# A change to a kernel

A Trainium2 kernel in raw Bass. Each change is traced through the code before it is run; then its result is given, and at the end why.

## The inputs

From the reference program:

~~~python
D_MODEL = 1024
BATCH = 1
SEQ = 256
DEPTH = 1
DEC_BATCH = 8
DEC_SEQ = 1
PAST_LEN = 2048
PAGE_SIZE = 128
N_BRANCH = 4
BR_WIDTH = D_MODEL // 2
N_GROUPS = 4
GROUP_CH = BR_WIDTH // N_GROUPS
CHUNK = 128
CONV_B_WIDTH = 3
POOL_WINDOWS = (2, 4, 8, 16)
POOL_STATE = max(POOL_WINDOWS) - 1
CONF_WIDTH = 31
N_EXPERTS = 64
TOP_K = 8
N_EXPERT_GROUPS = 8
TOPK_GROUPS = 4
D_EXPERT = D_MODEL // 4
D_SHARED = D_EXPERT
ROUTED_SCALE = 2.5
EPS = 1e-6
A_COLS = 2 * BR_WIDTH
B_COLS = 3 * BR_WIDTH
C_COLS = BR_WIDTH
D_COLS = 2 * BR_WIDTH
G_COLS = N_BRANCH * D_MODEL
IN_COLS = A_COLS + B_COLS + C_COLS + D_COLS + G_COLS
IN_SPLITS = (A_COLS, A_COLS + B_COLS, A_COLS + B_COLS + C_COLS, A_COLS + B_COLS + C_COLS + D_COLS)
kernel_name = "hybrid_gated_conv_pool_chunkmlp_moe_decoder_step"
~~~

The reference program's inputs, by name, type and shape:

~~~text
x_prompt: float32 [1, 256, 1024]
x_sample: float32 [8, 1, 1024]
state_conv: float32 [1, 8, 2, 512]
state_pool: float32 [1, 8, 15, 512]
state_conf: float32 [1, 8, 30, 512]
c_prompt: float32 [1, 1024]
c_sample: float32 [8, 1024]
ada_w: float32 [1, 1024, 6144]
ada_b: float32 [1, 6144]
norm1_g: float32 [1, 1024]
norm2_g: float32 [1, 1024]
w_in: float32 [1, 1024, 8192]
sgu_ln_g: float32 [1, 512]
sgu_ln_b: float32 [1, 512]
sgu_w: float32 [1, 4, 128, 128]
sgu_b: float32 [1, 4, 128]
conv_w: float32 [1, 3, 512]
pool_w: float32 [1, 4, 128, 128]
pool_scale: float32 [1, 512]
conf_w: float32 [1, 31, 512]
conf_b: float32 [1, 512]
conf_ln_g: float32 [1, 512]
conf_ln_b: float32 [1, 512]
w_branch: float32 [1, 4, 512, 1024]
w_out: float32 [1, 1024, 1024]
router_w: float32 [1, 1024, 64]
router_bias: float32 [1, 64]
e_gate: float32 [1, 64, 1024, 256]
e_up: float32 [1, 64, 1024, 256]
e_down: float32 [1, 64, 256, 1024]
s_gate: float32 [1, 1024, 256]
s_up: float32 [1, 1024, 256]
s_down: float32 [1, 256, 1024]
final_g: float32 [1024]
~~~

## The kernel

This version passes the check below. Parts that the changes do not touch are left out, as marked.

~~~python
from contextlib import ExitStack
import numpy as np
import concourse.bass as bass
from concourse import mybir
F32 = mybir.dt.float32
F32R = mybir.dt.float32r
I32 = mybir.dt.int32
BF16 = mybir.dt.bfloat16
ALU = mybir.AluOpType
ACT = mybir.ActivationFunctionType
AX = mybir.AxisListType
P = 128
D = 1024
KT = D // P
BR = D // 2
CT = BR // P
SEQ = 256
NS = 8
TOK = SEQ + NS
TILES = [(0, P), (P, P), (2 * P, NS)]
NC_ROWS = NS + 1
HC, HP, HF = 2, 15, 30
NE = 64
NG = 8
TOPG = 4
FE = D // 4
EPS = 1e-6
ROUTED_SCALE = 2.5
BLK = 512
UNIT = BLK // 2
ADA_TILE = 32
ADA_COLS = BLK // 4
# ... lines 33 to 41 left out
SPLIT_AT = {u: i for i, u in enumerate(SPLIT)}
FIRST_UNIT = SPLIT[0]
K_HALVES = SPLIT[0:2]
FIRST_BRANCH = SPLIT_AT["win", 8 + 2 * BR_ORDER[0], 0]
PER_BRANCH = 6
AHEAD = 4
# ... lines 48 to 54 stand in the diff
def jobs_of_mixer():
    out = ["cT", ("ada_first", 0)] + [("hT", m) for m in range(KT // 2)] + ["hT_samples", "prow0", ("modT", 0)]
    for kind, j in BLOCKS:
# ... lines 58 to 66 left out
        elif kind == "win":
# ... lines 68 to 73 left out
        elif kind == "br":
# ... lines 75 to 99 left out
CAP = P
ROUNDS = -(-TOK // CAP)
UNROLL = 4
NPARAM = 8
HALF = CAP // 2
QUARTER = CAP // 4
# ... lines 106 to 110 left out
ROWS_OF_JOB = (CAP, QUARTER, HALF, QUARTER)
ROWS_OF_LIGHT_JOB = (QUARTER, HALF, QUARTER, HALF)
ROWS_OF_FIRST_JOB = (CAP, CAP, QUARTER, HALF)
# ... lines 114 to 116 left out
LAST = NE // UNROLL - 1
LOOP_FROM = LIGHT_FIRST + 2
LAST_FULL = LIGHT_FIRST + FULL_GROUPS
LOOP_TO = LAST - 2
SHARED_IN = {1: (0,), 2: (1,)}
SUM_BANKS = (5, 6, 0, 5, 6, 0, 5, 0)
SHEETS = 2 * LAST + 3
# ... lines 124 to 129 stand in the diff
def bass_decoder_step(nc, x_prompt, x_sample, state_conv, state_pool, state_conf, c_prompt, c_sample,
                      ada_w, ada_b, norm1_g, norm2_g, w_in, sgu_ln_g, sgu_ln_b, sgu_w, sgu_b,
                      conv_w, pool_w, pool_scale, conf_w, conf_b, conf_ln_g, conf_ln_b,
                      w_branch, w_out, router_w, router_bias, e_gate, e_up, e_down,
                      s_gate, s_up, s_down, final_g,
                      y_prompt, y_sample, conv_p, pool_p, conf_p, conv_s, pool_s, conf_s, chunk_v_s,
                      h_table, y_even, y_odd):
    with ExitStack() as ctx:
# ... lines 138 to 149 left out
        psum = ctx.enter_context(nc.psum_tensor("psum", [P, NBANK, 512], F32))
# ... lines 151 to 172 left out
        x_sb = sb("x_sb", [P, 3, D])
        xn = sb_twin("xn", [P, 3, D])
        hT = sb_twin("hT", [P, KT, TOK])
        mod_room = sb_twin("mod_room", [P, 4 * D])
        mod = mod_room[0:NC_ROWS, :]
        bc = sb_twin("bc", [P, 4, D])
# ... lines 179 to 202 left out
        ident = sb("ident", [P, P])
# ... lines 204 to 209 left out
        st = sb("st", [P, 3, 8])
# ... lines 211 to 227 left out
        epsc = sb("epsc", [P, 1])
# ... lines 229 to 235 left out
        zeros = sb("zeros", [P, P])
# ... lines 237 to 249 left out
        y_rows = mT[:, :, :].rearrange("p k t -> p (k t)")[:, 0:2 * D].rearrange("p (b d) -> p b d", b=2)
# ... lines 251 to 262 left out
        accT = in_mid(KT * TOK).rearrange("p (c t) -> p c t", c=KT)
# ... lines 264 to 268 left out
        xnf = xn[:, :, :].rearrange("p t d -> p (t d)")
# ... lines 270 to 277 left out
        m_samples = poolH.rearrange("p c s h -> p (c s h)")[:, 0:KT * (SAMPLE_TILE + NS)].rearrange("p (k m) -> p k m", k=KT)
# ... lines 279 to 282 left out
        to_token = hTf[:, 1536:1536 + 2 * TOK].rearrange("p (a t) -> p a t", a=2)
# ... lines 284 to 286 left out
        rest = slot_gate[:, :, 0, :]
        sh_silu = mTf[:, 0:2 * TOK].rearrange("p (j t) -> p j t", j=2)
# ... lines 289 to 295 stand in the diff
        bank_free = [sem(f"bank_free{b}") for b in range(NBANK)]
        ring_full = [sem(f"ring_full{s}") for s in range(RING)]
        ada_full = [sem(f"ada_full{s}") for s in range(KT)]
        names = """cnt_ready ld_c ya_ready v_stored row_out rows_spread sh_load ld_mod2 consts tables_zero x2_sq
                   sh_down_load h2_stored up_done down_done x_xt x_w tokens_in to_token_ready bank3_copied bank4_gated sum_full sum_taken token_taken acc_gated last_sum x_fin x_gated x_added
# ... lines 301 to 307 stand in the diff
                   v_std y_hi_ready dn_ready yd_ready mrg_ready m_hi_ready
                   silu_ready x_silu fin_red fin_sq dve_chain slab_used first_half_used first_mod_ready sg_used  xgt_act xgt_dve actT_ready sort_in sort_rank job_ready ld_prow x_shift""".split()
        S = {n: sem(n) for n in names}
# ... lines 311 to 324 left out
        def rows_of(i, t, n, a, b):
            return mod[0:n, i * D + a:i * D + b] if t == 2 else bc[0:n, i, a:b]
# ... lines 327 to 329 left out
        def unit_source(kind, j, h):
            if kind == "br":
                return w_branch[0, j, :, h * BLK:(h + 1) * BLK].rearrange("(k p) n -> p k n", p=P)
# ... lines 333 to 366 left out
        def rows_used(i, j):
            if isinstance(i, int) and i == 0:
                return ROWS_OF_FIRST_JOB[j]
            if last_group(i):
                return QUARTER
            return (ROWS_OF_LIGHT_JOB if light_group(i) else ROWS_OF_JOB)[j]
# ... lines 373 to 392 left out
        def rows_at(i, j):
            at = place_of(i, j)[1]
            return slice(at, at + rows_used(i, j))
# ... lines 396 to 399 left out
        def next_sheet(i, j):
            if j == UNROLL - 1:
                return None if isinstance(i, int) and i == LAST else (i + 1, 0)
# ... lines 403 to 419 left out
        def slots_of(i, j):
            return max(rows_used(i, j), HALF)
        gate_v = e_gate[0].rearrange("e (p k) f -> e p (k f)", k=KT)
# ... lines 423 to 428 stand in the diff
        def extra_passes(eng, longest, step, prepare=None, finish=None):
            with eng.If(longest > CAP):
# ... lines 431 to 439 left out
        def _(sp):
            sp.dma_start(crow[0:NS], c_sample).then_inc(S["ld_c"], 16)
            sp.dma_start(crow[NS:NC_ROWS], c_prompt).then_inc(S["ld_c"], 16)
            def load(dst, src, name):
                sp.dma_start(dst, src).then_inc(S[name], 16)
            def load_ada(j):
                src = ada_w[0, :, j * BLK:(j + 1) * BLK].rearrange("(k p) n -> p k n", p=P)
# ... lines 447 to 496 left out
            for t0, p, a in ((0, P, 2), (SEQ, NS, 1)):
                sp.dma_start(y_odd[t0:t0 + p * a].rearrange("(p a) (b c) -> p (a b) c", p=p, c=P),
                             zeros[0:p, :].unsqueeze(1).to_broadcast([p, a * KT, P])).then_inc(S["tables_zero"], 16)
# ... lines 500 to 544 left out
            def extra(r, job, n):
                sp.wait_ge(S["x_xt"], n + 1)
                e = sp.value_load(order_i[0:1, bass.ds(job, 1)], min_val=0, max_val=NE - 1)
                for at, view in ((0, gate_v), (2048, up_v), (4096, down_v)):
# ... lines 549 to 564 stand in the diff
            def link(ins):
                n_chain[0] += 1
                ins.then_inc(S["pool_chain"], 1)
                pool.wait_ge(S["pool_chain"], n_chain[0])
            g = nc.gpsimd
            link(g.memset(ident[:], 0.0))
            g.affine_select(out=ident[:], in_=ident[:], compare_op=ALU.not_equal, fill=1.0, base=0,
                            pattern=[[-1, P]], channel_multiplier=1).then_inc(S["consts"], 1)
            g.memset(xn[:, 2, :], 0.0)
            g.memset(zeros[:], 0.0)
# ... lines 575 to 619 left out
            def spread(i):
# ... lines 621 to 623 left out
                if i == 2:
                    pool.wait_ge(S["g2_rows"], 1)
                if i in (1, 3):
                    pool.wait_ge(S["st_stored"], 6 * 16)
                g.dma_start(h_table[i:i + 1], mod[NS:NC_ROWS, i * D:(i + 1) * D]).then_inc(S["row_out"], 16)
                pool.wait_ge(S["row_out"], 16 * (i + 1))
                need(pool, S["rows_spread"], 16 * i)
                g.dma_start(bc[:, i, :], h_table[i:i + 1, :].to_broadcast([P, D])).then_inc(S["rows_spread"], 16)
# ... lines 632 to 634 left out
            for m, t in enumerate(MIX_ORDER):
                t0, n = TILES[t]
                pool.wait_ge(S["h2_ready"], m + 1)
                g.dma_start(h_table[t0:t0 + n], xn[0:n, t, :]).then_inc(S["h2_stored"], 16)
# ... lines 639 to 658 left out
            g.dma_start(fing, final_g.rearrange("(a d) -> a d", a=1).to_broadcast([P, D])).then_inc(S["ld_fin"], 16)
# ... lines 660 to 662 left out
            for i in range(LOOP_FROM):
                body(i)
            with pool.Fori(LOOP_FROM, LOOP_TO) as i:
# ... lines 666 to 671 stand in the diff
                g.indirect_dma_start(out=xg[0], out_offset=None, in_=h_table,
                                     in_offset=bass.IndirectOffsetOnAxis(ap=idx[:, 0, 0:1].bitcast(mybir.dt.uint32), axis=0),
                                     bounds_check=last_token, oob_is_err=False).then_inc(S["x_gat"], 16)
                pool.wait_ge(S["x_y"], n + 1)
                pool.sem_inc(S["dma_may_go"], 1)
                g.indirect_dma_start(out=y_odd, out_offset=bass.IndirectOffsetOnAxis(ap=idx[:, 0, 0:1].bitcast(mybir.dt.uint32), axis=0),
                                     in_=y_rows[:, 0, :], in_offset=None,
# ... lines 679 to 685 left out
        def _(pe):
            mm = nc.tensor.matmul
# ... lines 688 to 750 left out
            pe.wait_ge(S["x_norm"], 3)
# ... lines 752 to 765 left out
            def first_columns(half, cs, ks):
# ... lines 767 to 771 left out
                for k in ks:
                    pe.wait_ge(S["h_split"], CT * half + k + 1)
# ... lines 774 to 828 left out
            pe.wait_ge(S["v_ready"], 1)
            pe.wait_ge(S["ws_ready"], 1)
# ... lines 831 to 836 left out
            pe.wait_ge(S["ld_param"], NPARAM * 16)
            pe.wait_ge(S["pooled_ready"], CT)
# ... lines 839 to 841 left out
            for n, k in enumerate(BR_ORDER):
                if n == 3:
                    pe.wait_ge(S["dconv_ready"], 1)
# ... lines 845 to 849 left out
                if n == 3:
                    pe.wait_ge(S["sq_ready"], 1)
# ... lines 852 to 869 left out
            def turn_h(t):
                t0, n = TILES[t]
# ... lines 872 to 877 left out
            def mix(t, j, h, ks):
                t0, n = TILES[t]
# ... lines 880 to 908 left out
            def logits(out, t, ks):
                t0, n = TILES[t]
# ... lines 911 to 1042 left out
            def down(i, j):
# ... lines 1044 to 1048 left out
                if in_last:
                    pe.wait_ge(S["ys_act"], 2 * UNROLL * LAST + j)
                    pe.wait_ge(S["ys_dve"], 2 * UNROLL * LAST + j)
                else:
                    need(pe, S["ys_dve"], 2 * e - 1)
                if rows_used(i, j) == QUARTER:
                    for f in range(2):
                        for q in range(4):
                            if f == 0 and q == 2 and not in_last:
                                need(pe, S["ys_dve"], 2 * e)
                            last = mm(psum[q * QUARTER:(q + 1) * QUARTER, 3 + q // 2, 0:FE], a[:, f, 0:QUARTER], w[:, f, q * FE:(q + 1) * FE],
                                      start=(f == 0), stop=(f == 1), tile_position=(0, q * QUARTER))
                            if f and q % 2:
                                last.then_inc(S["down_done"], 1)
                elif rows_used(i, j) == CAP:
                    for h in range(2):
                        if h and not in_last:
                            need(pe, S["ys_dve"], 2 * e)
                        for f in range(2):
                            last = mm(psum[:, 3 + h, :], a[:, f, :], w[:, f, h * BLK:(h + 1) * BLK], start=(f == 0), stop=(f == 1))
                        last.then_inc(S["down_done"], 1)
                else:
                    if not in_last:
                        need(pe, S["ys_dve"], 2 * e)
                    for f in range(2):
                        left = mm(psum[HALF:CAP, 3, :], a[:, f, 0:HALF], w[:, f, 0:BLK], start=(f == 0), stop=(f == 1), tile_position=(0, HALF))
                        if f:
                            left.then_inc(S["down_done"], 1)
                        right = mm(psum[0:HALF, 4, :], a[:, f, 0:HALF], w[:, f, BLK:], start=(f == 0), stop=(f == 1), tile_position=(0, 0))
# ... lines 1078 to 1087 stand in the diff
                elif isinstance(i, int) and i == 1:
                    sheets, jobs, tokens = ((0, 0),), UNROLL, 3
                else:
                    sheets, jobs, tokens = ((1, 0), (0, 1)), UNROLL * i, in_tokens(i - 1, 1)
                pe.wait_ge(S["to_token_ready"], tokens)
                pe.wait_ge(S["ys_dve"], 2 * jobs)
# ... lines 1094 to 1097 left out
                for c in range(KT):
# ... lines 1099 to 1101 left out
                    for f in shared_in(i):
                        mm(out, sh_dn[:, f, c * P:(c + 1) * P], sh_actT[:, f, :], start=(f == shared_in(i)[0]), stop=False)
                    for b, a in sheets:
                        for y in y_sheets[b]:
                            last = mm(out, as_r(y[:, c * P:(c + 1) * P]), as_r(to_token[:, a, :]),
                                      start=((b, a) == sheets[0] and y is y_sheets[b][0] and not shared_in(i)),
                                      stop=((b, a) == sheets[-1] and y is y_sheets[b][1]))
                    last.then_inc(S["sum_full"], 1)
            def turn_sums(t, h):
                pe.wait_ge(S["acc_gated"], h + 1)
                for c in range(4):
                    mm(psum[:, LAST_BANKS[t][h], c * P:(c + 1) * P], accT[:, 4 * h + c, t * P:(t + 1) * P], ident[:, :],
                       start=(c == 0), stop=False)
# ... lines 1115 to 1124 stand in the diff
                turn_act(LAST, UNROLL - 1)
                turn_sums(1, 0)
                down(LAST, UNROLL - 1)
# ... lines 1128 to 1142 stand in the diff
                    pi, pj = (i if j else i - 1), (j - 1) % UNROLL
                    if not prev:
                        up(i, j, range(4))
# ... lines 1146 to 1177 left out
            body(LAST, last=True)
            last_sums()
            def extra(r, e, n):
                pe.wait_ge(S["x_oh"], n + 1)
                for t in range(3):
                    rhs = tab_job[:, t, :, :].rearrange("p e c -> p (e c)")[:, bass.ds(LISTC * e, LISTC)]
                    last = mm(psum[:, LIST_BANK, 0:LISTC], oh_job[:, 0, t, :], rhs, start=(t == 0), stop=(t == 2))
# ... lines 1185 to 1191 left out
                for k in range(KT):
                    last = mm(psum[:, 0, :], xgT[0][:, k, :], w_gu[0][:, k], start=(k == 0), stop=(k == KT - 1))
                last.then_inc(S["x_gu"], 1)
                pe.wait_ge(S["x_act"], n + 1)
                for h in range(2):
                    last = turn(psum[:, 2, h * P:(h + 1) * P], act[:, 0, h:FE:2], P)
                last.then_inc(S["x_tact"], 1)
                pe.wait_ge(S["x_actT"], n + 1)
                for h in range(2):
                    for f in range(2):
# ... lines 1202 to 1207 stand in the diff
            def link(ins):
                n_chain[0] += 1
                ins.then_inc(S["act_chain"], 1)
                ac.wait_ge(S["act_chain"], n_chain[0])
            def load(dst, src, name):
                ac.dma_start(dst, src).then_inc(S[name], 16)
            F = nc.scalar.activation
            load(x_sb[:, 0:2, :], x_prompt[0].rearrange("(t p) d -> p t d", p=P), "ld_x")
            load(x_sb[0:NS, 2, :], x_sample[:, 0, :], "ld_x")
# ... lines 1217 to 1223 left out
            F(crow[:, :], crow[:, :], ACT.Silu).then_inc(S["c_silu"], 1)
            def row_norm(src_sem, value, done):
                ac.wait_ge(src_sem, value)
                for t, (t0, n) in enumerate(TILES):
                    last = F(xn[0:n, t, :], x_sb[0:n, t, :], ACT.Square, accum_out=st[0:n, t, 0:1])
                link(last)
                F(st[:, :, 1], st[:, :, 0], ACT.Sqrt, scale=1.0 / D, bias=epsc[:, 0:1]).then_inc(done, 1)
# ... lines 1231 to 1233 left out
            def split_until(end):
                for m in range(n_split[0], min(end, 2 * len(SPLIT))):
# ... lines 1236 to 1238 left out
                    if u == ("out", 0, 0):
                        ac.wait_ge(S["dconv_ready"], 1)
# ... lines 1241 to 1248 left out
                    F(as_r(high(u, q)), low(u, q), ACT.Copy).then_inc(S["w_hi"], 1)
# ... lines 1250 to 1252 left out
            def h_high(k):
                ac.wait_ge(S["h_prompt"], k + 1)
                ac.wait_ge(S["h_ready"], k + 1)
                F(as_r(hT_hi[:, k, :]), hT[:, k, :], ACT.Copy).then_inc(S["h_hi"], 1)
# ... lines 1257 to 1263 left out
            for half in range(2):
                split_until(2 * half + 1)
                ac.wait_ge(S["g1_ready"], half + 1)
                for k in range(4 * half, 4 * half + 4):
                    await_freed(ac, ("hT", k // 2))
                    F(hT[:, k, 0:SEQ], hT[:, k, 0:SEQ], ACT.Identity, scale=G1[:, k, NS:NC_ROWS], bias=S1[:, k, NS:NC_ROWS]).then_inc(S["h_prompt"], 1)
# ... lines 1270 to 1284 left out
            def state_rows(name, rows, h, prompt, sample):
# ... lines 1286 to 1288 left out
                ac.dma_start(prompt[0, 0], rows[0:h, :]).then_inc(S["st_stored"], 16)
                ac.dma_start(sample[0, :, h - 1, :], rows[h:h + NS, :]).then_inc(S["st_stored"], 16)
            z_out(1, ACT.Gelu, lambda c: v_cols[:, c, :], None)
            z_out(7, ACT.Sigmoid, lambda c: tmpT[:, c, :], None)
            for c in range(CT):
                while_pe_on("win", 6, c // 2, c % 2)
                if c == 1:
                    ac.wait_ge(S["v_mean"], 1)
                    F(st[:, :, 6], st[:, :, 5], ACT.Sqrt, bias=epsc[:, 0:1]).then_inc(S["v_std"], 1)
# ... lines 1298 to 1300 left out
            ac.wait_ge(S["v_ready"], 1)
# ... lines 1302 to 1308 left out
            def split_y(n, k):
# ... lines 1310 to 1317 left out
                F(as_r(y_hi), ybr[:, k], ACT.Copy).then_inc(S["y_hi_ready"], 1)
            def merged_high(q):
                ac.wait_ge(S["mrg_ready"], q + 1)
                F(as_r(m_samples[:, 2 * q:2 * q + 2, 0:NS]), mT[:, 2 * q:2 * q + 2, SEQ:TOK], ACT.Copy)
                F(as_r(m_hi[:, 2 * q:2 * q + 2, 0:SEQ]), mT[:, 2 * q:2 * q + 2, 0:SEQ], ACT.Copy).then_inc(S["m_hi_ready"], 1)
            for n, k in enumerate(BR_ORDER):
                if n < 3:
                    split_y(n, k)
                else:
                    await_freed(ac, "cmean")
                    F(tmpT[:, :, :], dcv[:, :, :], ACT.Square).then_inc(S["sq_ready"], 1)
                for d in range(KT):
# ... lines 1330 to 1337 left out
                    if n == 3 and d == 3:
                        ac.wait_ge(S["dn_ready"], 1)
                        for c in range(CT):
                            F(ybr[:, 3, c, :], dcv[:, c, :], ACT.Silu, scale=col(c, R_CLNG), bias=col(c, R_CLNB)).then_inc(S["yd_ready"], 1)
# ... lines 1342 to 1348 left out
            def h2_out(t):
                t0, n = TILES[t]
# ... lines 1351 to 1353 left out
            for m, t in enumerate(MIX_ORDER):
                t0, n = TILES[t]
                ac.wait_ge(S["x2_ready"], X2_AT[t])
                link(F(squares[0:n, :], x_sb[0:n, t, :], ACT.Square, accum_out=st[0:n, t, 0:1]))
                F(st[0:n, t, 1:2], st[0:n, t, 0:1], ACT.Sqrt, scale=1.0 / D, bias=epsc[0:n, 0:1]).then_inc(S["x2_sq"], 1)
# ... lines 1359 to 1375 left out
            def rows_out(i, s):
                ac.wait_ge(S["xt_done"], sheet_of(i, s) + 1)
                need(ac, S["up_done"], jobs_before_buffer(i, s))
                F(xgT[buffer_of(i, s)][:, 0:4, :], psum[:, 5, :].rearrange("p (k c) -> p k c", k=4), ACT.Copy).then_inc(S["xgt_act"], 1)
            def act_out(i, j):
# ... lines 1381 to 1385 left out
                F(actT[:, j % 2, :, 0:n], psum[:, 2, 0:at].rearrange("p (h c) -> p h c", h=2)[:, :, 0:n], ACT.Copy).then_inc(S["actT_ready"], 1)
            def gate_out(i, j):
                e = UNROLL * i + j
                n = slots_of(i, j)
                width = P if rows_used(i, j) == QUARTER else FE
                ac.wait_ge(S["up_done"], e + 1)
                need(ac, S["act_ready"], e - 1)
                F(silu[0:n, j % 2, 0:width], psum[CAP - n:CAP, j % 2, 0:width], ACT.Silu).then_inc(S["silu_ready"], 1)
            def y_out(i, j):
                e = UNROLL * i + j
                n, rows = rows_used(i, j), rows_at(i, j)
                high = y_sheets[buffer_of(i, place_of(i, j)[0])][0]
                if not first_group(i):
                    ac.wait_ge(S["sum_full"], KT * (i + 1))
                elif j > 1:
                    ac.wait_ge(S["sum_full"], KT)
                for h in range(2):
                    ac.wait_ge(S["down_done"], 2 * e + 1 + h)
                    if n == QUARTER:
                        for q in (2 * h, 2 * h + 1):
                            last = F(as_r(high[rows, q * FE:(q + 1) * FE]), psum[q * n:(q + 1) * n, 3 + h, 0:FE], ACT.Copy)
                    else:
                        p0 = CAP - n if h == 0 else 0
                        last = F(as_r(high[rows, h * BLK:(h + 1) * BLK]), psum[p0:p0 + n, 3 + h, :], ACT.Copy)
# ... lines 1410 to 1416 stand in the diff
                        if q == 2:
# ... lines 1418 to 1429 stand in the diff
                    prev = not (first and j == 0)
                    pi, pj = (i if j else i - 1), (j - 1) % UNROLL
# ... lines 1432 to 1438 left out
                    elif prev:
# ... lines 1440 to 1451 left out
            for i in range(LOOP_TO, LAST):
                body(i)
            longest = longest_list(ac)
            body(LAST, last=True)
            act_out(LAST, UNROLL - 1)
            raw_out(UNROLL - 1)
            def extra(r, e, n):
                ac.wait_ge(S["x_gu"], n + 1)
                F(silu[:, 0, :], psum[:, 0, 0:FE], ACT.Silu).then_inc(S["x_silu"], 1)
                ac.wait_ge(S["x_tact"], n + 1)
# ... lines 1462 to 1472 stand in the diff
            V = nc.vector
            def mark(ins):
# ... lines 1475 to 1477 left out
            def link(ins):
                ve.wait_ge(S["dve_chain"], mark(ins))
# ... lines 1480 to 1486 left out
            V.reciprocal(rc[:], rc[:])
            link(V.tensor_scalar(tokid[:], tokid[:], -BIG, None, ALU.add))
            V.tensor_copy(tab[:, :, :, 0], tokid[:].unsqueeze(2).to_broadcast([P, 3, NE]))
# ... lines 1490 to 1492 left out
            link(V.tensor_tensor(ident_two[:], ident[:, 0:NE], ident[:, NE:P], ALU.add))
# ... lines 1494 to 1532 left out
            def h_low(k):
                ve.wait_ge(S["h_hi"], k + 1)
                V.tensor_tensor(as_r(hT[:, k, :]), hT[:, k, :], as_r(hT_hi[:, k, :]).bitcast(F32), ALU.subtract).then_inc(S["h_split"], 1)
            def h_samples(k):
# ... lines 1537 to 1539 left out
                V.tensor_tensor(hT[:, k, SEQ:TOK], hT[:, k, SEQ:TOK], S1[:, k, 0:NS], ALU.add).then_inc(S["h_ready"], 1)
            ve.wait_ge(S["x_sq"], 1)
            link(V.reciprocal(st[:, :, 2], st[:, :, 1]))
            for t, (t0, n) in enumerate(TILES):
                V.tensor_scalar(xn[0:n, t, :], x_sb[0:n, t, :], st[0:n, t, 2:3], None, ALU.mult).then_inc(S["x_norm"], 1)
# ... lines 1545 to 1582 left out
            def pooled(c):
# ... lines 1584 to 1586 left out
                for r in range(c + 1):
                    d = 1 << r
                    dst = sums[:, r % 2, :]
# ... lines 1590 to 1602 left out
                V.scalar_tensor_tensor(ybr[:, 2, c, SEQ:], part, 1.0 / win, new, ALU.mult, ALU.subtract).then_inc(S["pooled_ready"], 1)
# ... lines 1604 to 1614 left out
            ve.wait_ge(S["ld_param"], NPARAM * 16)
            for c in range(CT):
                last = V.tensor_scalar(wdiag[:, c, :], ident[0:NS, 0:NS], w00[:, c:c + 1], None, ALU.mult)
            last.then_inc(S["ws_ready"], 1)
# ... lines 1619 to 1641 left out
            for c in range(CT):
# ... lines 1643 to 1647 left out
                if c == 2:
                    last.then_inc(S["v_ready"], 1)
# ... lines 1650 to 1683 left out
            def merged_low(q):
# ... lines 1685 to 1687 left out
                V.tensor_tensor(as_r(mT[:, d:d + 2, 0:SEQ]), mT[:, d:d + 2, 0:SEQ], as_r(m_hi[:, d:d + 2, 0:SEQ]).bitcast(F32), ALU.subtract).then_inc(S["m_split"], 2)
# ... lines 1689 to 1693 left out
            for n, k in enumerate(BR_ORDER):
# ... lines 1695 to 1697 left out
                for d in range(KT):
# ... lines 1699 to 1704 left out
                    if n == 3 and d == 2:
                        await_freed(ve, "cvar")
                        link(V.reciprocal(stat[:, 1, :], stat[:, 0, :]))
                        V.tensor_tensor(dcv[:, :, :], dcv[:, :, :], stat[:, 1:2, :].to_broadcast([P, CT, TOK]), ALU.mult).then_inc(S["dn_ready"], 1)
# ... lines 1709 to 1718 left out
                if n == 2:
                    ve.wait_ge(S["dve_chain"], n_chain[0])
                    ve.sem_inc(S["dconv_ready"], 1)
                for d in range(KT):
# ... lines 1723 to 1726 left out
                    if d == 3:
                        ada_out(5 + 2 * n)
                        if n == 2:
                            await_freed(ve, ("ada", 9))
                            V.scalar_tensor_tensor(mod[:, 2 * D:3 * D], mod[:, 2 * D:3 * D], 1.0, bc[0:NC_ROWS, 2, :], ALU.add, ALU.mult).then_inc(S["g2_rows"], 1)
# ... lines 1732 to 1748 left out
            for t, j in MIX_JOBS:
                t0, n = TILES[t]
# ... lines 1751 to 1760 left out
                V.tensor_tensor(x_sb[0:n, t, a], x_sb[0:n, t, a], xn[0:n, t, a], ALU.add).then_inc(S["x2_ready"], 1)
# ... lines 1762 to 1767 left out
                V.scalar_tensor_tensor(xn[0:n, t, :], xn[0:n, t, :], st[0:n, t, 2:3], rows_of(1, t, n, 0, D), ALU.mult, ALU.add).then_inc(S["h2_ready"], 1)
            def by_group(ap):
                return ap.rearrange("p t (g e) -> p t g e", g=NG)
            def route(ts):
# ... lines 1772 to 1801 left out
                V.tensor_tensor(sel[:, ts], sel[:, ts], valid[:, ts].unsqueeze(2).to_broadcast([P, n, NE]), ALU.mult).then_inc(S["sel_ready"], 1)
# ... lines 1803 to 1864 left out
            def rows_out_of_last(s):
                rows = slice(HALF, CAP) if s == 0 else slice(0, HALF)
                return V.tensor_scalar(idx[rows, s, :], zeros[rows, 0:1], BIG, None, ALU.add)
            def take_tokens(i):
# ... lines 1869 to 1871 left out
                if last_group(i):
                    V.tensor_copy(token_of[0:HALF, 0:1], idx[0:HALF, 0, :])
                    V.tensor_copy(token_of[HALF:CAP, 0:1], idx[HALF:CAP, 1, :]).then_inc(S["token_taken"], 1)
# ... lines 1875 to 1897 left out
            def y_out(i, j):
                e = UNROLL * i + j
                n, rows = rows_used(i, j), rows_at(i, j)
                high, low = y_sheets[buffer_of(i, place_of(i, j)[0])]
                for h in range(2):
                    ve.wait_ge(S["ys_act"], 2 * e + 1 + h)
                    if n == QUARTER:
                        parts = [(psum[q * n:(q + 1) * n, 3 + h, 0:FE], slice(q * FE, (q + 1) * FE)) for q in (2 * h, 2 * h + 1)]
                    else:
                        p0 = CAP - n if h == 0 else 0
# ... lines 1908 to 1910 left out
                    last.then_inc(S["ys_dve"], 1)
            def gated_out(j):
                e = UNROLL * LAST + j
                n, a, rows = rows_used(LAST, j), 0, rows_at(LAST, j)
                ve.wait_ge(S["down_done"], 2 * e + 2)
                ve.wait_ge(S["sum_full"], KT * (LAST + 1))
# ... lines 1917 to 1923 left out
                last.then_inc(S["bank4_gated"], 1)
                ve.wait_ge(S["bank3_copied"], j + 1)
# ... lines 1926 to 1930 left out
                last.then_inc(S["ys_dve"], 1)
# ... lines 1932 to 1936 left out
            def add_sums(i):
                for c in range(KT):
                    ve.wait_ge(S["sum_full"], KT * i + c + 1)
                    out = psum[:, sum_bank(c), 0:TOK]
                    if first_group(i):
                        V.tensor_copy(accT[:, c, :], out).then_inc(S["sum_taken"], 1)
                    else:
                        V.tensor_tensor(accT[:, c, :], accT[:, c, :], out, ALU.add).then_inc(S["sum_taken"], 1)
# ... lines 1945 to 2018 left out
            def gate_sums():
                await_freed(ve, "gateT")
                ve.wait_ge(S["sum_taken"], KT * (LAST + 1))
                for h in range(2):
                    a = slice(4 * h, 4 * h + 4)
                    V.tensor_tensor(accT[:, a, 0:SEQ], accT[:, a, 0:SEQ], gate_col[:, a].unsqueeze(2).to_broadcast([P, 4, SEQ]), ALU.mult).then_inc(S["acc_gated"], 1)
# ... lines 2025 to 2051 left out
            for i in range(2, LOOP_FROM):
                body(i)
            with ve.Fori(LOOP_FROM, LOOP_TO) as i:
# ... lines 2055 to 2060 stand in the diff
            def shift_smaller():
                for j in range(FIXED, UNROLL):
                    V.tensor_scalar(posm_job[:, :, j], posm_job[:, :, j], float(CAP - rows_used(0, j)), None, ALU.add)
                by_job = posm_job[:, :, UNROLL:].rearrange("p t (i j) -> p t i j", j=UNROLL)
                for a, b, kinds in ((0, LIGHT_FIRST, ROWS_OF_LIGHT_JOB), (LIGHT_FIRST, LAST_FULL, ROWS_OF_JOB), (LAST - 1, LAST, (QUARTER,) * UNROLL)):
                    for j, rows in enumerate(kinds):
                        last = V.tensor_scalar(by_job[:, :, a:b, j], by_job[:, :, a:b, j], float(CAP - rows), None, ALU.add)
                last.then_inc(S["x_shift"], 1)
                ve.wait_ge(S["x_shift"], 1)
            def extra(r, e, n):
                for t in range(3):
                    last = V.tensor_scalar(oh_job[:, 0, t, :], row_order[0][:], posm_job[:, t, bass.ds(e, 1)], float(-CAP * r), ALU.subtract, ALU.is_equal)
# ... lines 2073 to 2079 left out
                ve.wait_ge(S["x_silu"], n + 1)
                V.scalar_tensor_tensor(act[:, 0, :], psum[:, 0, FE:2 * FE], gcol[:, 0, :], silu[:, 0, :], ALU.mult, ALU.mult).then_inc(S["x_act"], 1)
                ve.wait_ge(S["x_dn"], n + 1)
# ... lines 2083 to 2118 stand in the diff
        "w_branch", "w_out", "router_w", "router_bias", "e_gate", "e_up", "e_down",
        "s_gate", "s_up", "s_down", "final_g"]
_OUTS = [(1, SEQ, D), (NS, 1, D), (1, 1, HC, BR), (1, 1, HP, BR), (1, 1, HF, BR),
         (1, NS, HC, BR), (1, NS, HP, BR), (1, NS, HF, BR), (1, NS, 1, BR)]
def kernel(**inputs):
# ... lines 2124 to 2131 left out
    for i, shape in enumerate(_OUTS):
# ... lines 2133 to 2135 left out
    args.append(nc.dram_tensor("y_odd", (TOK, D), F32, kind="Internal").ap())
# ... lines 2137 to 2139 left out
~~~

## The check

Each version is built for the chip and then run in the instruction-level simulator with its race detector on. The run must end, and the outputs must be finite and agree with the reference within bounds. A version can fail by a data race, a semaphore race, a deadlock, NaN or inf, wrong values, a read of memory that it has not written, or a refusal by the build. The simulator fills memory that was never written with NaN and refuses most reads of bytes that still belong to an earlier tile.

## Change 1, to the kernel above

~~~diff
--- before.py
+++ after.py
@@ -48,7 +48,7 @@
 BEHIND = 3
 MIX_JOBS = ((2, 0), (0, 0), (2, 1), (0, 1), (1, 0), (1, 1))
 MIX_ORDER = (2, 0, 1)
-FINAL_ORDER = (0, 1, 2)
+FINAL_ORDER = (0, 2, 1)
 X2_AT = {t: MIX_JOBS.index((t, 1)) + 1 for t in MIX_ORDER}
 LIST_BANK = 7
 STATE_BEHIND = {3: ["st_conf"], 5: ["st_conv"], 2: ["st_pool"]}
@@ -124,6 +124,7 @@
 LAST_BANKS = ((5, 6), (0, 1))
 SAMPLE_BANK = LIST_BANK
 SAMPLE_TILE = 32
+SAMPLE_PARTS = 4
 SLOTF = 2 * KT * FE + 2 * D
 LISTC = 6
 TOK_HI = 256
@@ -289,7 +290,9 @@
         sh_actT = bc[:, 0, 0:2 * TOK].rearrange("p (j t) -> p j t", j=2)
         sh_part = mod_room[:, 2 * D:2 * D + BLK]
         sh_dn = mod_room[:, 0:2 * D].rearrange("p (j n) -> p j n", j=2)
-        raw_rows = mod_room[:, 0:2 * D].rearrange("p (a d) -> p a d", a=2)
+        raw_rows = mod_room[:, 0:D]
+        part_x, part_gate, part_fing, part_gated = [mod_room[:, D + n * FE:D + (n + 1) * FE] for n in range(4)]
+        same_sample = mod_room[:, 3 * D - P:3 * D]
         fing = bc[:, 1, :]
         oh = bc[:, 1, 0:6 * P].rearrange("p (b t c) -> p b t c", b=2, t=3)
         bank_full = [sem(f"bank_full{b}") for b in range(NBANK)]
@@ -301,7 +304,7 @@
                    fin_ready out_done pool_chain ld_stage wg_masked states_done w_hi w_lo h2_ready
                    lst_ready idx_ready xt_done dma_may_go ys_act ys_dve x2_ready
                    ld_fin x_idx x_gat x_y x_sc st_stored c_silu
-                   x_norm h_split v_ready ws_ready ld_param pooled_ready g2_rows dconv_ready sq_ready
+                   parts_ready same_ready part_sq part_summed x_norm h_split v_ready ws_ready ld_param pooled_ready g2_rows dconv_ready sq_ready
                    y_split m_split sel_ready h_raw oh_ready list_done act_ready
                     tact_done x_oh x_list x_xgt x_gu x_act x_tact x_actT
                    x_dn act_chain ld_x x_sq g1_ready h_prompt h_ready h_hi v_mean
@@ -423,6 +426,8 @@
         up_v = e_up[0].rearrange("e (p k) f -> e p (k f)", k=KT)
         down_v = e_down[0].rearrange("e (p j) n -> e p (j n)", j=2)
         fin_y, fin_extra = [wexp[:, r, 0:3 * D].rearrange("p (t d) -> p t d", t=3) for r in (1, 2)]
+        def sample_parts():
+            return [(slice(SAMPLE_TILE * q, SAMPLE_TILE * q + NS), slice(q * FE, (q + 1) * FE)) for q in range(SAMPLE_PARTS)]
         def longest_list(eng):
             eng.wait_ge(S["cnt_ready"], 1)
             return eng.value_load(cnt_i[0:1, 0:1], min_val=0, max_val=TOK)
@@ -549,16 +554,21 @@
                     sp.dma_start(wexp[:, 0, at:at + 2048], view[bass.ds(e, 1)].rearrange("e p n -> (e p) n")).then_inc(S["x_w"], 16)
             def load_added():
                 sp.wait_ge(S["x_sc"], 16 * NE * (ROUNDS - 1))
-                for t, (t0, n) in enumerate(TILES):
+                for t, (t0, n) in enumerate(TILES[:2]):
                     sp.dma_start(fin_extra[0:n, t], y_odd[t0:t0 + n]).then_inc(S["x_fin"], 16)
+                for rows, a in sample_parts():
+                    sp.dma_start(fin_extra[rows, 2, 0:FE], y_odd[SEQ:TOK, a]).then_inc(S["x_fin"], 16)
             sp.wait_ge(S["down_done"], 2 * NE)
             extra_passes(sp, longest_list(sp), extra, finish=load_added)
             for m, t in enumerate(FINAL_ORDER):
                 t0, n = TILES[t]
                 sp.wait_ge(S["fin_ready"], m + 1)
-                dst = y_sample[:, 0, :] if t == 2 else y_prompt[0, t0:t0 + n, :]
-                sp.dma_start(dst, x_sb[0:n, t, :]).then_inc(S["out_done"], 16)
-            sp.wait_ge(S["out_done"], 3 * 16)
+                if t == 2:
+                    for rows, a in sample_parts():
+                        sp.dma_start(y_sample[:, 0, a], part_x[rows]).then_inc(S["out_done"], 16)
+                else:
+                    sp.dma_start(y_prompt[0, t0:t0 + n, :], x_sb[0:n, t, :]).then_inc(S["out_done"], 16)
+            sp.wait_ge(S["out_done"], (2 + SAMPLE_PARTS) * 16)
         @block.gpsimd
         def _(pool):
             n_chain = [0]
@@ -666,6 +676,16 @@
                 body(i)
             for i in range(LOOP_TO, LAST):
                 body(i)
+            pool.wait_ge(S["sum_full"], KT * 3)
+            pool.wait_ge(S["ld_fin"], 16)
+            g.memset(mod_room[:, D:D + 2 * FE], 0.0)
+            for q in range(SAMPLE_PARTS):
+                rows = slice(SAMPLE_TILE * q, SAMPLE_TILE * (q + 1))
+                last = g.tensor_copy(part_fing[rows], fing[rows, q * FE:(q + 1) * FE])
+            link(last)
+            for rows, a in sample_parts():
+                g.dma_start(part_x[rows], x_sb[0:NS, 2, a]).then_inc(S["parts_ready"], 16)
+                g.dma_start(part_gate[rows], mod[0:NS, 3 * D + a.start:3 * D + a.stop]).then_inc(S["parts_ready"], 16)
             def extra(r, e, n):
                 pool.wait_ge(S["x_idx"], n + 1)
                 pool.sem_inc(S["dma_may_go"], 1)
@@ -1078,10 +1098,12 @@
                     right.then_inc(S["down_done"], 1)
             def last_sum(t, h):
                 t0, n = TILES[t]
-                out = psum[SAMPLE_TILE * h:SAMPLE_TILE * h + n, SAMPLE_BANK, :] if t == 2 else psum[:, LAST_BANKS[t][h], :]
-                y = raw_rows if t == 2 else y_rows
-                return mm(out, to_token[:, 0, t0:t0 + n], y[:, 0, h * BLK:(h + 1) * BLK], start=False, stop=True,
-                          tile_position=(0, SAMPLE_TILE * h if t == 2 else 0))
+                return mm(psum[:, LAST_BANKS[t][h], :], to_token[:, 0, t0:t0 + n], y_rows[:, 0, h * BLK:(h + 1) * BLK], start=False, stop=True)
+            def last_sum_of_samples():
+                for rows, a in sample_parts():
+                    last = mm(psum[rows, SAMPLE_BANK, 0:FE], to_token[:, 0, SEQ:TOK], raw_rows[:, a], start=False, stop=True,
+                              tile_position=(0, rows.start))
+                return last
             def sums(i):
                 if first_group(i):
                     sheets, jobs, tokens = ((0, 0), (1, 1)), 2, 2
@@ -1115,10 +1137,12 @@
             def turn_first_sums():
                 pe.wait_ge(S["lst_ready"], NE)
                 pe.wait_ge(S["sum_taken"], KT * (LAST + 1))
+                for a in range(2):
+                    mm(psum[:, SAMPLE_BANK, a * P:(a + 1) * P], zeros[:, :], zeros[:, :], start=(a == 0), stop=False)
                 for c in range(KT):
-                    p0 = SAMPLE_TILE * (c // 4)
-                    mm(psum[p0:p0 + NS, SAMPLE_BANK, (c % 4) * P:(c % 4 + 1) * P], accT[:, c, SEQ:TOK], ident[:, :],
-                       start=(c % 4 == 0), stop=False, tile_position=(0, p0))
+                    p0 = SAMPLE_TILE * (c // 2)
+                    mm(psum[p0:p0 + NS, SAMPLE_BANK, (c % 2) * P:(c % 2 + 1) * P], accT[:, c, SEQ:TOK], ident[:, :],
+                       start=False, stop=False, tile_position=(0, p0))
                 for h in range(2):
                     turn_sums(0, h)
             def last_sums():
@@ -1128,15 +1152,14 @@
                 pe.wait_ge(S["act_ready"], NE)
                 turn_sums(1, 1)
                 pe.wait_ge(S["to_token_ready"], in_tokens(LAST, 0))
-                for t in FINAL_ORDER:
-                    for h in (1, 0):
-                        if t == 2:
-                            pe.wait_ge(S["ys_act"], 2 * UNROLL * LAST + UNROLL)
-                        elif h:
-                            pe.wait_ge(S["bank4_gated"], UNROLL)
-                        else:
-                            pe.wait_ge(S["ys_dve"], 2 * UNROLL * LAST + UNROLL)
-                        last_sum(t, h).then_inc(S["last_sum"], 1)
+                pe.wait_ge(S["bank4_gated"], UNROLL)
+                last_sum(0, 1).then_inc(S["last_sum"], 1)
+                pe.wait_ge(S["ys_dve"], 2 * UNROLL * LAST + UNROLL)
+                last_sum(0, 0).then_inc(S["last_sum"], 1)
+                pe.wait_ge(S["ys_act"], 2 * UNROLL * LAST + UNROLL)
+                last_sum_of_samples().then_inc(S["last_sum"], 1)
+                for h in (1, 0):
+                    last_sum(1, h).then_inc(S["last_sum"], 1)
             def body(i, first=False, last=False):
                 for j in range(UNROLL):
                     prev = not (first and j == 0)
@@ -1202,6 +1225,9 @@
                         last = mm(psum[:, 3 + h, :], actT[:, 0, f, :], w_dn[0][:, f, h * BLK:(h + 1) * BLK], start=(f == 0), stop=(f == 1))
                 last.then_inc(S["x_dn"], 1)
             extra_passes(pe, longest, extra)
+            pe.wait_ge(S["same_ready"], 1)
+            pe.wait_ge(S["part_sq"], 1)
+            mm(psum[:, SAMPLE_BANK, 0:1], same_sample, st[:, 2, 0:1], start=True, stop=True).then_inc(S["part_summed"], 1)
         @block.scalar
         def _(ac):
             n_chain = [0]
@@ -1410,7 +1436,7 @@
                     last.then_inc(S["ys_act"], 1)
             def raw_out(j):
                 e = UNROLL * LAST + j
-                n, a, rows = rows_used(LAST, j), 0, rows_at(LAST, j)
+                n, rows = rows_used(LAST, j), rows_at(LAST, j)
                 ac.wait_ge(S["down_done"], 2 * e + 1)
                 if n == QUARTER:
                     for q in range(4):
@@ -1418,12 +1444,12 @@
                             last.then_inc(S["bank3_copied"], 1)
                             ac.wait_ge(S["down_done"], 2 * e + 2)
                             ac.wait_ge(S["bank4_gated"], j + 1)
-                        last = F(raw_rows[rows, a, q * FE:(q + 1) * FE], psum[q * n:(q + 1) * n, 3 + q // 2, 0:FE], ACT.Copy)
+                        last = F(raw_rows[rows, q * FE:(q + 1) * FE], psum[q * n:(q + 1) * n, 3 + q // 2, 0:FE], ACT.Copy)
                 else:
-                    F(raw_rows[rows, a, 0:BLK], psum[CAP - n:CAP, 3, :], ACT.Copy).then_inc(S["bank3_copied"], 1)
+                    F(raw_rows[rows, 0:BLK], psum[CAP - n:CAP, 3, :], ACT.Copy).then_inc(S["bank3_copied"], 1)
                     ac.wait_ge(S["down_done"], 2 * e + 2)
                     ac.wait_ge(S["bank4_gated"], j + 1)
-                    last = F(raw_rows[rows, a, BLK:D], psum[0:n, 4, :], ACT.Copy)
+                    last = F(raw_rows[rows, BLK:D], psum[0:n, 4, :], ACT.Copy)
                 last.then_inc(S["ys_act"], 1)
             def body(i, first=False, last=False):
                 for j in range(UNROLL):
@@ -1462,11 +1488,17 @@
                 F(actT[:, 0], psum[:, 2, 0:2 * P].rearrange("p (h c) -> p h c", h=2), ACT.Copy).then_inc(S["x_actT"], 1)
             extra_passes(ac, longest, extra, finish=lambda: ac.wait_ge(S["x_added"], 1))
             F(sqrt_first[:], epsc[:], ACT.Sqrt)
-            for m, t in enumerate(FINAL_ORDER):
-                n = TILES[t][1]
-                ac.wait_ge(S["fin_red"], m + 1)
-                link(F(xn[0:n, t, :], x_sb[0:n, t, :], ACT.Square, accum_out=st[0:n, t, 0:1]))
-                F(st[0:n, t, 1:2], st[0:n, t, 0:1], ACT.Sqrt, scale=1.0 / D, bias=epsc[0:n, 0:1]).then_inc(S["fin_sq"], 1)
+            def prompt_norm(t):
+                link(F(xn[:, t, :], x_sb[:, t, :], ACT.Square, accum_out=st[:, t, 0:1]))
+                F(st[:, t, 1:2], st[:, t, 0:1], ACT.Sqrt, scale=1.0 / D, bias=epsc[:, 0:1]).then_inc(S["fin_sq"], 1)
+            ac.wait_ge(S["fin_red"], 1)
+            prompt_norm(0)
+            ac.wait_ge(S["fin_red"], 2)
+            F(xn[:, 2, 0:FE], part_x, ACT.Square, accum_out=st[:, 2, 0:1]).then_inc(S["part_sq"], 1)
+            ac.wait_ge(S["part_summed"], 1)
+            F(st[:, 2, 1:2], psum[:, SAMPLE_BANK, 0:1], ACT.Sqrt, scale=1.0 / D, bias=epsc[:, 0:1]).then_inc(S["fin_sq"], 1)
+            ac.wait_ge(S["fin_red"], 3)
+            prompt_norm(1)
         @block.vector
         def _(ve):
             n_chain = [0]
@@ -2055,6 +2087,9 @@
                 body(i)
             for i in range(LOOP_TO, LAST):
                 body(i)
+            link(V.tensor_reduce(same_sample[:, 0:SAMPLE_TILE], ident[:, :].rearrange("p (q m) -> p m q", q=SAMPLE_PARTS), AX.X, ALU.add))
+            V.tensor_copy(same_sample[:, SAMPLE_TILE:].rearrange("p (q m) -> p q m", m=SAMPLE_TILE),
+                          same_sample[:, 0:SAMPLE_TILE].unsqueeze(1).to_broadcast([P, SAMPLE_PARTS - 1, SAMPLE_TILE])).then_inc(S["same_ready"], 1)
             longest = longest_list(ve)
             body(LAST, last=True)
             gated_out(UNROLL - 1)
@@ -2083,36 +2118,39 @@
                 V.tensor_copy(y_rows[:, 0, :].rearrange("p (b n) -> p b n", b=2), psum[:, 3:5, :]).then_inc(S["x_y"], 1)
                 ve.wait_ge(S["x_sc"], 16 * n + 16)
             def add_extra():
-                ve.wait_ge(S["x_fin"], 3 * 16)
-                for t, (t0, n) in enumerate(TILES):
-                    V.tensor_tensor(fin_extra[0:n, t], fin_extra[0:n, t], rows_of(3, t, n, 0, D), ALU.mult).then_inc(S["x_gated"], 1)
-                    ve.wait_ge(S["x_gated"], t + 1)
-                    last = V.tensor_tensor(x_sb[0:n, t, :], x_sb[0:n, t, :], fin_extra[0:n, t], ALU.add)
+                ve.wait_ge(S["x_fin"], (2 + SAMPLE_PARTS) * 16)
+                places = [(fin_extra[:, t], bc[:, 3, :], x_sb[:, t, :]) for t in range(2)]
+                places += [(fin_extra[rows, 2, 0:FE], part_gate[rows], part_x[rows]) for rows, a in sample_parts()]
+                for m, (y, by, x) in enumerate(places):
+                    V.tensor_tensor(y, y, by, ALU.mult).then_inc(S["x_gated"], 1)
+                    ve.wait_ge(S["x_gated"], m + 1)
+                    last = V.tensor_tensor(x, x, y, ALU.add)
                 last.then_inc(S["x_added"], 1)
                 ve.wait_ge(S["x_added"], 1)
             ve.wait_ge(S["dve_chain"], n_chain[0])
-            for m, t in enumerate(FINAL_ORDER):
-                n = TILES[t][1]
-                for h in (1, 0):
-                    a = slice(h * BLK, (h + 1) * BLK)
-                    ve.wait_ge(S["last_sum"], 2 * m + 2 - h)
-                    if t == 2:
-                        p0 = SAMPLE_TILE * h
-                        last = V.tensor_tensor(fin_y[0:n, t, a], psum[p0:p0 + n, SAMPLE_BANK, :], rows_of(3, t, n, a.start, a.stop), ALU.mult)
-                    else:
-                        last = V.tensor_tensor(x_sb[0:n, t, a], x_sb[0:n, t, a], psum[0:n, LAST_BANKS[t][h], :], ALU.add)
-                if t == 2:
-                    link(last)
-                    last = V.tensor_tensor(x_sb[0:n, t, :], x_sb[0:n, t, :], fin_y[0:n, t], ALU.add)
-                last.then_inc(S["fin_red"], 1)
+            def add_prompts(t, h):
+                a = slice(h * BLK, (h + 1) * BLK)
+                return V.tensor_tensor(x_sb[:, t, a], x_sb[:, t, a], psum[:, LAST_BANKS[t][h], :], ALU.add)
+            ve.wait_ge(S["last_sum"], 1)
+            add_prompts(0, 1)
+            ve.wait_ge(S["last_sum"], 2)
+            add_prompts(0, 0).then_inc(S["fin_red"], 1)
+            ve.wait_ge(S["last_sum"], 3)
+            ve.wait_ge(S["parts_ready"], 2 * SAMPLE_PARTS * 16)
+            link(V.tensor_tensor(part_gated, psum[:, SAMPLE_BANK, 0:FE], part_gate, ALU.mult))
+            V.tensor_tensor(part_x, part_x, part_gated, ALU.add).then_inc(S["fin_red"], 1)
+            ve.wait_ge(S["last_sum"], 4)
+            add_prompts(1, 1)
+            ve.wait_ge(S["last_sum"], 5)
+            add_prompts(1, 0).then_inc(S["fin_red"], 1)
             ve.wait_ge(S["fin_red"], 3)
             extra_passes(ve, longest, extra, shift_smaller, add_extra)
             ve.wait_ge(S["ld_fin"], 16)
             for m, t in enumerate(FINAL_ORDER):
-                n = TILES[t][1]
                 ve.wait_ge(S["fin_sq"], m + 1)
-                link(V.reciprocal(st[0:n, t, 2:3], st[0:n, t, 1:2]))
-                V.scalar_tensor_tensor(x_sb[0:n, t, :], x_sb[0:n, t, :], st[0:n, t, 2:3], fing[0:n, :], ALU.mult, ALU.mult).then_inc(S["fin_ready"], 1)
+                link(V.reciprocal(st[:, t, 2:3], st[:, t, 1:2]))
+                x, by = (part_x, part_fing) if t == 2 else (x_sb[:, t, :], fing)
+                V.scalar_tensor_tensor(x, x, st[:, t, 2:3], by, ALU.mult, ALU.mult).then_inc(S["fin_ready"], 1)
 _INS = ["x_prompt", "x_sample", "state_conv", "state_pool", "state_conf", "c_prompt", "c_sample",
         "ada_w", "ada_b", "norm1_g", "norm2_g", "w_in", "sgu_ln_g", "sgu_ln_b", "sgu_w", "sgu_b",
         "conv_w", "pool_w", "pool_scale", "conf_w", "conf_b", "conf_ln_g", "conf_ln_b",
~~~

### Trace

1. Hunks in order.
 - FINAL_ORDER becomes (0, 2, 1), and SAMPLE_PARTS = 4 is added.
 - raw_rows shrinks to mod_room[:, 0:D]. part_x, part_gate, part_fing and part_gated take columns 1024, 1280, 1536 and 1792, 256 each. same_sample takes 2944:3072.
 - Semaphores parts_ready, same_ready, part_sq and part_summed are added, as is the helper sample_parts().
 - SP: load_added and the output stores split the samples in four; out_done target is (2+4)*16.
 - Pool: waits, a memset, four copies and eight DMAs after its last body.
 - PE: last_sum is reduced, last_sum_of_samples is new, bank 7 gets a zero fill and a four-quadrant layout, the tail is reordered, and a final one-column matmul is added.
 - ACT: raw_out indices change, and the final norms are unrolled.
 - Vector: builds same_sample, add_extra has six places, and the final adds are unrolled.

2. Geometry. sample_parts gives rows 0:8, 32:40, 64:72, 96:104 with columns 0:256, 256:512, 512:768, 768:1024. In turn_first_sums, c=0,1 go to p0=0, c=3 to p0=32 at columns 128:256, and c=7 to p0=96 at 128:256. Chunk c holds model columns 128c onward, so c=7 is 896:1024, the second half of part 3. last_sum_of_samples adds raw_rows[:, a] to the same quadrants. The layouts agree.

3. Are all 128 partitions of bank 7, columns 0:256, written before Vector reads `psum[:, SAMPLE_BANK, 0:FE]`? The a=0 zero matmul has start=True over 128 partitions: it clears the bits of the bank on all four quadrants and writes 0:128. The a=1 matmul, start=False, finds clear bits and overwrites 128:256 with 0. The c matmuls then find set bits and add. A matmul with M=8 leaves rows 8..31 of its quadrant untouched (the Trainium skill, PSUM), so they stay 0. No matmul with stop=True writes those rows; by the same page last_mm has no observable effect on hardware.

4. Is the zeros operand ready for PE? `g.memset(zeros[:], 0.0)` follows the first increment of consts, so PE's wait for consts 1 alone does not cover it. Pool links a later memset before it stores h2 and gathers tokens that every PE group consumes, and lst_ready NE and the last group lie behind that. Ordered.

5. Bank 7 owners. PE waits lst_ready NE before the fill, so the lists have left the bank. Vector reads it after last_sum 3. PE's new matmul writes it after part_sq; ACT increments part_sq only after fin_red 2, which Vector's add sets after the linked psum read. ACT reads column 0 after part_summed. The extra passes, which also use LIST_BANK, are earlier on PE and start from Vector after fin_red 3. No two engines meet in bank 7.

6. The last-sum numbering. PE increments: 1 = (0,1), 2 = (0,0), 3 = samples, 4 = (1,1), 5 = (1,0). Vector waits 1, 2, 3, 4, 5 in that order. (0,1) needs y_rows 512:1024, covered by bank4_gated 4; (0,0) is covered by ys_dve +4; the samples need raw_rows, whose four 32-row jobs are covered by ys_act +4. Both (1,h) come after all of these. Default tile placement suits the 128-row outputs.

7. mod_room reuse. Columns 1024:2048 held sh_dn j=1, read by sums(2) through SHARED_IN {2: (1,)}. Pool waits sum_full KT*3 = 24, which is the c=7 increment of sums(2). sums(1) reads only j=0. ACT's raw_rows writes stay in 0:1024. The gate rows at 3072:4096 are untouched. sh_part spans 2048:2560, short of 2944. Rows i=2 of mod, which include 2944:3072, were last read in h2 work on Vector, which has linked later work of its own since then and before it writes same_sample. Lines 279 to 282 and 284 to 286 are left out, so any other alias there cannot be checked.

8. Pool block. The memset covers 1024:1536, part_x and part_gate on all partitions. The copies fill part_fing 1536:1792 in four 32-row pieces from fing, after ld_fin. Is the memset finished before the DMAs write part_x? `link(last)` waits only for the last copy, on partitions 96:128. The GPSIMD page warns that consecutive Pool instructions are no barrier between cores. An instruction completes, though, only once all eight cores signal, idle ones by a dummy request, and each core takes instructions in turn; the last copy's completion therefore implies every core passed the memset. The copies touch other columns. That closes it, through the increment being attached to an engine instruction.

9. DMA sources. x_sb[0:8, 2] was last written before h2_ready, on which Pool waited; the old final writes to it are removed. mod[0:8, 3D:4D] was produced before spread(3), whose exact wait lies in lines left out. parts_ready reaches 8*16 = 128, and Vector waits 2*4*16 = 128, the complete total, so a partial count cannot pass. That wait also orders the Pool memset and part_fing before Vector.

10. same_sample. The reduce over q of ident viewed "p m q" gives 1 where p%32 = m. It is linked, then copied to the other 96 columns: 32 + 3*32 = 128. As lhsT, out[j] sums st[p,2,0] over p%32 = j%32, the four parts of one sample. Each of the 128 st values comes from a Square over 256 finite values: samples or zeros, as rows outside have 0 + 0*0. Sqrt of 0 with eps bias is finite. Is the linked count still exact after the Fori? The old code also linked after it and waited on n_chain[0], so the static count continues there.

11. The norm chain. fin_sq 1 is t=0, 2 is t=2, 3 is t=1, matching FINAL_ORDER in Vector and SP. ACT waits part_summed; PE waits same_ready (Vector, before body(LAST)) and part_sq (ACT, just before). Neither waits on a later ACT step: no cycle. With extra passes, ACT first waits x_added, which Vector sets after fin_red 3, itself fed by PE's last sums, already issued. No cycle there either. Vector's in-place scale of part_x follows fin_sq 2, behind the Square.

12. Could ACT's `xn[:, 2, 0:FE]` hit live data? It now covers 128 partitions instead of 8. Some xnf aliases are in omitted lines. At fin_red 2 the remaining normal work reads to_token (hT), y_rows (mT), mod_room, bc, st, x_sb, epsc and PSUM. The old code already overwrote xn tiles 0 and 1 in full here. Nothing printed still reads tile 2.

13. Extra path. x_fin is two plus four DMAs = 96, and the wait is (2+4)*16. The six places run x_gated 1..6. fin_extra, part_gate and part_x share a start quadrant for every piece. The SP stores total 96 on out_done. Operands are legal: one PSUM input for the multiply, no PSUM on Pool, partition starts at 0/32/64/96, and 4-byte types throughout.

14. Weighing. No printed line gives a fault. The riskiest new access is Vector's full-height read of bank 7, closed by the zero matmuls with start=(a == 0); next is Pool's overwrite of sh_dn, closed by the wait for KT*3. Residual risk sits in unseen aliases of mod_room and xn. The forecast is a pass.

Verdict before the run: it passes the check (chance of passing: 83 in 100).

### Result

The version failed with a data race.

~~~text
RaceCondition: Serialization hazard (Pool instruction with Q7 core 2 reading SBUF partitions 32-47 then Pool instruction with Q7 core 0 reading SBUF partitions 32-47): the earlier instruction completes at semaphore $241 >= 256 and engine Pool has only waited for $241 >= 240 when the current instruction issues; two Q7 cores both reading, or both writing, the same 16 SBUF partitions at the same time can corrupt data and hang the Pool engine (seen on trn2 hardware). Make the Pool engine wait for the earlier instruction's completion before it issues the current one.
Earlier instruction:
I-808 :  PL DMACopy out=[dt.float32@xn_set+1024:[[3072, 128], [1, 1024]]] in=[dt.float32@h_table_set:[[1024, 264], [1, 1024]], dt.uint32@idx_set:[[3, 128], [1, 1]], R[Pool_last_token]] queue=qPoolDynamic mode=Copy oob_is_err=False cce_op=AluOpType.bypass single_packet=False ant_dge_precooked=False  update:S[gathered1]+=16
Current instruction:
I-817 :  PL TensorCopy out=[dt.float32@mod_room_set+132608:[[4096, 32], [1, 256]]] in=[dt.float32@bc_set+132352:[[4096, 32], [1, 256]]] 
~~~

## Trying a fix

The message pairs I-808, a Pool gather whose index is read by core 2 on partitions 32-47, with I-817, the q = 1 `g.tensor_copy(part_fing[rows], ...)`: 132608 = 32*4096 + 1536. A Pool compute operand's cores are counted from its start partition, so core 0 reads partitions 32-47 there. The gather completes at 256, and Pool has waited only for 240. The new copy set this off. The unlinked memset just before it has the same slip: its core 2 and this copy's core 0 both write partitions 32-47, and q = 2 and 3 repeat that further up. A repair must keep shifted starts out of Pool compute or wait for every earlier user. Four DMAs for `part_fing` remove all these pairs; the memset then needs its own link, and Vector must count the DMAs.

~~~diff
--- before.py
+++ after.py
@@ -679,9 +679,8 @@
             pool.wait_ge(S["sum_full"], KT * 3)
             pool.wait_ge(S["ld_fin"], 16)
-            g.memset(mod_room[:, D:D + 2 * FE], 0.0)
+            link(g.memset(mod_room[:, D:D + 2 * FE], 0.0))
             for q in range(SAMPLE_PARTS):
                 rows = slice(SAMPLE_TILE * q, SAMPLE_TILE * (q + 1))
-                last = g.tensor_copy(part_fing[rows], fing[rows, q * FE:(q + 1) * FE])
-            link(last)
+                g.dma_start(part_fing[rows], fing[rows, q * FE:(q + 1) * FE]).then_inc(S["parts_ready"], 16)
             for rows, a in sample_parts():
                 g.dma_start(part_x[rows], x_sb[0:NS, 2, a]).then_inc(S["parts_ready"], 16)
@@ -2137,5 +2136,5 @@
             add_prompts(0, 0).then_inc(S["fin_red"], 1)
             ve.wait_ge(S["last_sum"], 3)
-            ve.wait_ge(S["parts_ready"], 2 * SAMPLE_PARTS * 16)
+            ve.wait_ge(S["parts_ready"], 3 * SAMPLE_PARTS * 16)
             link(V.tensor_tensor(part_gated, psum[:, SAMPLE_BANK, 0:FE], part_gate, ALU.mult))
             V.tensor_tensor(part_x, part_x, part_gated, ALU.add).then_inc(S["fin_red"], 1)
~~~

The remaining Pool compute instruction of the block starts at partition 0, so its cores match the gather's. Its link orders it before the DMAs into `part_x` and `part_gate`. Twelve DMAs give `parts_ready` 192, and Vector waits for all 192 before it reads any part. The DMAs read `fing` after `ld_fin`. The remaining risks are the link's count after the loop and an alias of `mod_room` or `xn` in left-out lines that the first fault hid. A pass is likely. Chance of passing: 77 in 100.

The patched version passed the check.

The run confirms that the gather's clash with the shifted copy is gone, with the `parts_ready` total of 192 and the memset's own link in place; the patched version was not run on a chip. The patch cures the fault and keeps the four-part sample layout. What it gives up is the on-engine copy: four more DMAs now fill `part_fing`. The memset-and-copy pairs were never reported, and no run tested the link alone. No other printed Pool compute instruction starts above partition 0.

## Why change 1 failed

The deciding rule comes from the message: two Q7 cores must not both read, or both write, the same 16 partitions unless Pool has waited for the earlier instruction. Before the change the printed Pool compute instructions all started at partition 0, which keeps each core on its usual partitions. The waits on `sum_full` and `ld_fin` order PE's reads and the load of `fing`, not the gather's cores. A chip can be harmed too, since the hazard is real on trn2. The Trainium skill's GPSIMD Engine Reference agrees that Pool program order does not synchronise the cores.

The trace in hindsight. Step 8 went wrong. It asked only whether the memset finished before the DMAs, and closed with "the last copy's completion therefore implies every core passed the memset". It never asked which core serves partition 32 in a copy starting there, nor which Pool instruction was still open before the block.

The printed block was enough to find a fault without the gather: the memset and the copies stand there with no wait between them. "The copies touch other columns" does not help, because the rule goes by partitions. Step 14's "No printed line gives a fault" is therefore false. The patched version has neither pair, since no shifted Pool copy is left in the block.

Step 13's "Operands are legal" tested start partitions but not the core map.

To carry over. When compute instructions are added on Pool, work out the Q7 core for each 16 partitions from the operand's start, and require that Pool has waited for the completion of any earlier Pool instruction, gathers included, in which another core reads partitions that the new one reads, or writes partitions that the new one writes, whatever the columns. A read of bytes that an earlier Pool instruction wrote, or a write over bytes that an earlier one reads or writes, needs its wait or an explicit drain as an ordinary data dependency.
